# A change to a kernel

A Trainium2 kernel in raw Bass. Each change is traced through the code before it is run; then its result is given, and at the end why.

## The inputs

From the reference program:

~~~python
D_MODEL = 1024
BATCH = 1
SEQ = 256
DEPTH = 1
CHUNK = 64
N_META = 16
Q_BLOCK = 128
SB_HEADS = 8
SB_HEAD_DIM = 64
SB_WIDTH = SB_HEADS * SB_HEAD_DIM
MLA_HEADS = 8
MLA_Q_LORA = 384
MLA_KV_LORA = 256
MLA_NOPE = 64
MLA_ROPE = 32
MLA_V = 64
MLA_WIDTH = MLA_HEADS * MLA_V
ROPE_THETA = 10000.0
N_BRANCH = 2
IN_COLS = 3 * SB_WIDTH + MLA_Q_LORA + MLA_KV_LORA + MLA_ROPE + N_BRANCH * D_MODEL
D_FF = 2816
EPS = 1e-6
NEG_INF = -1e30
PAD_CHUNK_ID = 2 ** 30
N_HEADS = 8
HEAD_DIM = 64
ATTN_WIDTH = N_HEADS * HEAD_DIM
CONV_WIDTH = D_MODEL // 2
CONV_KERNEL = 31
N_EXPERTS = 32
TOP_K = 4
D_EXPERT = D_MODEL
SWIGLU_LIMIT = 7.0
SWIGLU_ALPHA = 1.702
MOE_BLOCK = 128
RMS_EPS = 1e-5
LN_EPS = 1e-5
N_MOD = 6
COL_SIZES = (CONV_WIDTH, CONV_WIDTH,
             ATTN_WIDTH, ATTN_WIDTH, ATTN_WIDTH,
             N_HEADS,
             D_MODEL, D_MODEL)
IN_COLS_2 = sum(COL_SIZES)
_drawn_inputs = setup_inputs
def setup_inputs(seed=0):
    out = dict(first_inputs(seed))
    for name, value in second_inputs(seed + 1).items():
        if name != "x":
            out[name + "_2"] = value
    return out
def setup_inputs(seed=0):
    import zlib
    import numpy as np
    out = dict(_drawn_inputs(seed))
    spreads = {}
    factors = {'ffn1_pre_g': 3.162,
     'ffn1_post_g': 4.167,
     'mix_pre_g': 2.759,
     'b_gate': 7.509,
     'q_norm_g': 8.0,
     'kv_norm_g': 8.0,
     'mix_post_g': 3.677,
     'ffn2_pre_g': 5.335,
     'ffn2_post_g': 7.506,
     'b_ada_2': 3.853,
     'norm1_g_2': 8.0,
     'conv_b_2': 55.12,
     'conv_ln_g_2': 38.978,
     'conv_ln_b_2': 64.0,
     'norm2_g_2': 3.195,
     'b_router_2': 29.313,
     'b_exp_in_2': 23.69,
     'b_exp_out_2': 64.0}
    for name, (base, spread) in spreads.items():
        noise = np.random.default_rng([zlib.crc32(name.encode()), seed]).standard_normal(out[name].shape)
        drawn = base * np.exp(spread * noise) if base else spread * noise
        out[name] = __import__('jax').numpy.asarray(drawn.astype(out[name].dtype))
    for name, factor in factors.items():
        out[name] = (out[name] * factor).astype(out[name].dtype)
    return out
~~~

## The kernel

This version passes the check below. Parts that the changes do not touch are left out, as marked.

~~~python
import concourse.bass as bass
from concourse import mybir
from concourse.alu_op_type import AluOpType as ALU
from contextlib import ExitStack
import numpy as np
P = 128
D = 1024
KD = D // P
SEQ = 256
META = 16
TOK = SEQ + META
FF = 2816
NF = FF // P
HEADS = 8
# ... lines 15 to 26 left out
BLK = 16
# ... lines 28 to 86 left out
CONST = {}
# ... lines 88 to 92 left out
        CONST[name] = (at, n)
        at += n
    return at
NCONST = _const_columns()
# ... lines 97 to 120 left out
    put("cos", np.tile(np.concatenate([np.cos(ang), np.cos(ang)]), (4, 1)))
    put("sin", np.tile(np.concatenate([-np.sin(ang), np.sin(ang)]), (4, 1)))
# ... lines 123 to 130 left out
def build(nc, xT_in, stream, ada, c_in, cols_in, const_in, w_exp_in, w_exp_out, b_exp, out):
# ... lines 132 to 138 left out
    with ctx:
        def sb(name, shape, dt=f32):
            return ctx.enter_context(nc.sbuf_tensor(name, shape, dt))
        def sem(name):
            return ctx.enter_context(nc.semaphore(name))
# ... lines 144 to 167 left out
        cst = sb("cst", [P, NCONST])
# ... lines 169 to 175 left out
        bank = [ctx.enter_context(nc.psum_tensor(f"bank{i}", [P, 512], f32)) for i in range(8)]
        def const(name, lo=0, hi=None, rows=P):
            at, n = CONST[name]
            return cst[0:rows, at + lo:at + (n if hi is None else hi)]
        def vec(name, i=0, n=1, rows=P):
            at, _ = COLS[name]
            return col[0:rows, at + i:at + i + n]
# ... lines 183 to 232 left out
        lat = a.take(7, TOK)
# ... lines 234 to 237 left out
        lat_sq = arena[:, a.at:a.at + 5 * TOK].rearrange("p (a b) -> p a b", a=5)
        graw = a.take(16, SEQ)
        uq = a.take(8, SEQ)
        kn = a.take(4, TOK)
        v2 = a.take(3, 512)
        t_e = a.take(2, 640)
# ... lines 244 to 251 stand in the diff
        y_area_at = ring_at + (SLOTS - 1) * PIECE * 4
        y_hi, y_lo = [at_place(f"y_sb_{n}", [P, 4, SEQ], f32r, over=y_area_at + i * 4096)[0]
                      for i, n in enumerate(("hi", "lo"))]
        sb_at = arena_at + 7 * TOK * 4
        yy_hi, yy_lo = [at_place(f"y_mla_{n}", [P, 4, SEQ], f32r, over=sb_at + i * 4096)[0]
                        for i, n in enumerate(("hi", "lo"))]
# ... lines 258 to 271 left out
        lfn = a.take(2, HEADS)
# ... lines 273 to 288 left out
        dead = CONST["cap"][0]
        y2 = cst[:, dead:dead + 4 * SEQ].rearrange("p (a b) -> p a b", a=4)
        assert dead + 4 * SEQ <= CONST["sel"][0]
# ... lines 292 to 296 left out
        S = a.take(2, SLOT_TOK)
# ... lines 298 to 307 left out
        gl, gs, hm = (cst[:, dead + 512 * i:dead + 512 * i + 512] for i in range(3))
# ... lines 309 to 344 left out
        dve_chain = sem("dve_chain")
# ... lines 346 to 364 left out
        AT = {
# ... lines 366 to 372 left out
            proj: bases(("lat", 7), ("qk", 8), ("v", 1), ("uq", 8), ("ukv", 5), ("gates", 16), ("o1", 8),
# ... lines 374 to 385 left out
        hid_split = sem("hid_split")
        w_high = sem("w_high")
        w_split = sem("w_split_pool")
        w_lower = sem("w_lower_dve")
        down_ready = sem("down_ready")
        down_out = sem("down_out")
# ... lines 392 to 397 stand in the diff
        la_ready = sem("la_ready")
        cap_done = sem("cap_done")
        at_done = sem("at_done")
        av_done = sem("av_done")
        y_out = sem("y_out")
        y_part = {n: sem(f"y_lower_{n}") for n in ("sb", "mla")}
        soft = {k: {n: sem(f"{n}_{k}") for n in ("scores", "maxed", "exped", "normed", "pt", "pt_v", "pt_a",
# ... lines 405 to 411 stand in the diff
        conv_out = sem("conv_out")
        logf_ready = sem("logf_ready")
        logf_t = sem("logf_t")
        logf_n = sem("logf_n")
        f_sums = sem("f_sums")
        f_out = sem("f_out")
# ... lines 418 to 456 left out
        def real(x):
            return x[:, META:TOK]
        block = ctx.enter_context(nc.Block())
        @block.sync
        def _(sp):
# ... lines 462 to 469 left out
            for p in range(DENSE):
# ... lines 471 to 478 left out
                if p == 3:
                    sp.dma_start(cst[:, NFIRST:], const_in[:, NFIRST:]).then_inc(const_rest, 16)
# ... lines 481 to 536 left out
        def _(pe):
# ... lines 538 to 558 left out
            def ffn(f, at, lo):
                w = TOK - lo
                base = f * NF
                def first_tiles():
# ... lines 563 to 565 left out
                    for k in range(KD):
                        pe.wait_ge(x_split, AT[x_split]["f2_pre"] + k + 1)
                        for j in range(2):
                            for g in range(2):
                                c0 = (g * KD + k) * P
# ... lines 571 to 577 left out
                def up_tile(j, piece, hid_at, first=False):
                    pe.wait_ge(w_lower, piece)
                    pe.wait_ge(hid_ready, hid_at)
                    for g in range(2):
                        for k in range(KD):
                            c0 = (g * KD + k) * P
# ... lines 584 to 601 left out
                for m in range(KD):
                    pe.wait_ge(down_out, f * KD + m + 1)
                    for k in range(NF):
                        p, c0 = at_block // BLK, at_block % BLK * P
# ... lines 606 to 695 left out
            for i in range(4, 7):
                pe.wait_ge(evac["lat"], (i - 3) if i < 6 else 5)
                tile(cur, bank[i % 2][:, 0:TOK], lambda k: split_x(k, 0, TOK), KD, proj)
            for i in range(8):
                if i >= 2:
                    pe.wait_ge(evac["qk"], i - 1)
                lo = META if i < 4 else 0
                tile(cur, bank[2 + i % 2][:, 0:TOK - lo], lambda k: split_x(k, lo, TOK), KD, proj)
            pe.wait_ge(evac["lat"], 7)
            v_parts = ((META, P), (META + P, P), (0, META))
            natural(cur, KD, [(bank[4 + t][0:n, :], lambda k, c0=c0, n=n: split_x(k, c0, c0 + n))
                              for t, (c0, n) in enumerate(v_parts)], proj)
# ... lines 708 to 714 left out
            for i in range(8):
                if i >= 2:
                    pe.wait_ge(evac["uq"], i - 1)
                tile(cur, bank[2 + i % 2][:, 0:SEQ], lambda k: lat[:, k, META:TOK], 3, proj)
            pe.wait_ge(n_out, AT[n_out]["ckv"] + 2)
            for i in range(4):
                if i >= 2:
                    pe.wait_ge(evac["ukv"], i - 1)
                tile(cur, bank[i % 2][:, 0:TOK], lambda k: lat[:, 3 + k, :], 2, proj)
            pe.wait_ge(evac["v"], 3)
            natural(cur, 2, [(bank[4 + t][0:n, :], lambda k, c0=c0, n=n: lat[:, 3 + k, c0:c0 + n])
                             for t, (c0, n) in enumerate(v_parts)], proj)
            pe.wait_ge(evac["uq"], 8)
            pe.wait_ge(evac["ukv"], 7)
            def gate_tile(i, which):
                if i >= 2:
                    pe.wait_ge(evac[which], i - 1)
                tile(cur, bank[6 + i % 2][:, 0:SEQ], lambda k: split_x(k, META, TOK) if which == "gates"
                     else split_x(k, 0, SEQ), KD, proj)
            def gate_half(i, part):
                if part == 0 and i >= 2:
                    pe.wait_ge(evac["gates"], i - 1)
                for k in range(part * KD // 2, (part + 1) * KD // 2):
                    _, parts, back = cur.take()
                    begin, last = three(bank[6 + i % 2][:, 0:SEQ], *parts, *split_x(k, META, TOK), k == 0, k == KD - 1)
# ... lines 740 to 744 left out
            def rows(x, j, n=64):
                return x[64 * j:64 * j + n]
            def z(h):
# ... lines 748 to 752 left out
                kk, qq = rows(sb_k[:, m, :], j), rows(sb_q[:, m, :], j)
                mm(X[:, 0:256], kk[:, META:META + P], qq, start=True, stop=False, tile_position=pos,
                   skip_group_check=True)
                mm(X[:, 256:384], kk[:, META + P:TOK], qq[:, P:SEQ], start=False, stop=False, tile_position=pos,
                   skip_group_check=True)
                mm(Y[0:META, 0:256], kk[:, 0:META], qq, start=True, stop=False, tile_position=pos,
                   skip_group_check=True).then_inc(z_ready, 1)
            def suffix(h):
                pe.wait_ge(sp_done, h + 1)
                X, Y, sp_ = bank[h % 2], bank[2 + h % 2], t_sp[:, h % 2, :]
                tri, no = const("neg_tri_ge"), const("neg_ones")
                kw = dict(start=False, skip_group_check=True)
# ... lines 765 to 767 left out
                mm(Y[0:META, 0:256], no[:, 0:META], sp_[:, 0:256], stop=False, **kw)
                mm(Y[0:META, 128:256], no[:, 0:META], sp_[:, 256:384], stop=False, **kw)
                mm(Y[0:META, 0:256], const("neg_tri_ge", 0, META, META), sp_[0:META, 384:640], stop=True,
                   **kw).then_inc(la_ready, 1)
            def pv(h, v, ready, parts):
# ... lines 773 to 775 left out
                for n, (vt, n_rows, ap, lo) in enumerate(parts):
                    last = mm(o[:, lo:SEQ], v[0:n_rows, vt, 64 * h:64 * h + 64], ap,
                              start=(n == 0), stop=(n == len(parts) - 1), tile_position=pos,
                              skip_group_check=True)
                last.then_inc(ready, 1)
            def av(h):
# ... lines 782 to 785 left out
                pv(h, sb_v, av_done,
                   ((0, P, t[:, 0:256], 0), (1, P, t[:, 256:384], P), (2, META, t[0:META, 384:640], 0)))
            gi = 0
            z(0)
            for h in range(HEADS):
                gate_half(gi, 0)
                if h + 1 < HEADS:
# ... lines 793 to 795 left out
                gi += 1
                if h:
                    av(h - 1)
            av(HEADS - 1)
            def scores_mla(h):
                m, j = h // 2, h % 2
                if h >= 2:
# ... lines 803 to 818 stand in the diff
                pe.wait_ge(s["normed"], h + 1)
                if h:
                    pe.wait_ge(s["pt_v"], h)
                    if kind == "mla":
                        pe.wait_ge(s["pt_a"], h)
                for o, i in parts:
                    last = nc.tensor.transpose(o, i, const("ident"))
                last.then_inc(s["pt"], 1)
            def pt_mla(h):
                p = p_sb[:, h % 2, :]
                b2, b3 = bank[2], bank[3]
                transposes("mla", h, p, ((b3[0:META, 0:P], p[:, 0:META]), (b2[:, 0:P], p[:, META:144]),
                                         (b3[0:META, P:256], p[:, 144:160]), (b2[:, P:256], p[:, 160:288]),
                                         (b2[:, 256:384], p[:, 288:416])))
            def pv_mla(h):
# ... lines 834 to 841 left out
                pv(h, v2, s["pv"],
                   ((0, P, t[:, 0:256], 0), (1, P, t[:, 256:384], P), (2, META, t[0:META, 384:640], 0)))
            scores_mla(0)
            for h in range(HEADS):
                gate_half(gi, 0)
                if h + 1 < HEADS:
# ... lines 848 to 853 left out
            pv_mla(HEADS - 1)
# ... lines 855 to 875 left out
            ffn(1, FFN2_AT, META)
# ... lines 877 to 888 left out
            for k in range(KD):
                last = mm(bank[6][0:HEADS, 0:SEQ], vec("w_f", k * HEADS, HEADS), x_mix2[:, k, :],
                          start=(k == 0), stop=(k == KD - 1))
            last.then_inc(proj, 1)
            kw = dict(skip_group_check=True)
# ... lines 894 to 915 left out
            def scores_fa(h):
# ... lines 917 to 919 left out
                Bk = bank[h % 2]
                q_, k_ = rows(q2[:, m, :], j), rows(k2[:, m, :], j)
                for t, (c0, n) in enumerate(((0, P), (P, SEQ))):
                    mm(Bk[:, c0:c0 + n], q_[:, t * P:t * P + P], k_[:, 0:n], start=True, stop=False,
                       tile_position=(64 * j, 0), skip_group_check=True)
                    mm(Bk[:, c0:c0 + n], const("sel", h * P, h * P + P, HEADS), neg_f[0:8, 0:n],
                       start=False, stop=False, skip_group_check=True)
                    last = mm(Bk[:, c0 + n - P:c0 + n], ident_b[:, :], causal_b[:, :],
                              start=False, stop=True, skip_group_check=True)
# ... lines 929 to 1023 left out
            def first(e, ks):
                for k in ks:
                    pe.wait_ge(in_place, e * SLOTS + (k + 1))
                    for gu in range(2):
                        for j, pos, pr in halves:
                            c0 = gu * D + j * 512
# ... lines 1030 to 1072 left out
            with pe.Fori(0, n_blocks) as g:
                e = pe.value_load(block_i[0:1, bass.ds(g, 1)], min_val=0, max_val=E - 1)
                pe.wait_ge(m_oh1, g + 1)
                for gu in range(2):
                    for j, pos, pr in halves:
                        c0 = gu * D + j * 512
# ... lines 1079 to 1106 left out
                for k in range(KD):
# ... lines 1108 to 1110 left out
                    for j, pos, pr in halves:
                        c0 = (k % 2) * D + j * 512
# ... lines 1113 to 1124 left out
        def _(act):
            A = nc.scalar.activation
            act.dma_start(cst[:, 0:NFIRST], const_in[:, 0:NFIRST]).then_inc(const_sem, 16)
# ... lines 1128 to 1140 left out
            def squares(n, tiles, src, after=None, first=0):
                for m in range(tiles):
# ... lines 1143 to 1152 left out
            def split_piece(p, it=None):
# ... lines 1154 to 1157 left out
                A(w_hi[:, BUF[p], :], ring[:, p % RING, :], ACT.Copy).then_inc(w_high, 1)
            def split_input(n, x, width, lo=0):
                for m in range(KD):
                    act.wait_ge(n_out, AT[n_out][n] + m + 1)
                    A(x_hi[:, m, lo:lo + width], x[:, m, 0:width], ACT.Copy).then_inc(x_high, 1)
# ... lines 1163 to 1170 left out
            def ffn(f, at, w):
# ... lines 1172 to 1187 left out
                for i in range(NF, FFN_PIECES):
                    split_piece(at + i + 2)
                    while m < KD and (m + 1) * NF <= (i - NF + 1) * BLK:
# ... lines 1191 to 1193 left out
                        A(nrm[:, m, 0:w], b, ACT.Copy).then_inc(down_out, 1)
# ... lines 1195 to 1215 left out
            for i in range(7):
                two_ahead(i, MIX1_AT, MIX1_AT + MIX1_PROJ - 1)
                act.wait_ge(proj, AT[proj]["lat"] + i + 1)
                A(lat[:, i, :], bank[i if i < 4 else i % 2][:, 0:TOK], ACT.Copy).then_inc(evac["lat"], 1)
            act.wait_ge(evac["lat"], 5)
            for i in range(8):
                two_ahead(7 + i, MIX1_AT, MIX1_AT + MIX1_PROJ - 1)
                act.wait_ge(proj, AT[proj]["qk"] + i + 1)
                if i < 4:
                    A(sb_q[:, i, :], bank[2 + i % 2][:, 0:SEQ], ACT.Copy, scale=0.125).then_inc(evac["qk"], 1)
                else:
                    A(sb_k[:, i - 4, :], bank[2 + i % 2][:, 0:TOK], ACT.Copy).then_inc(evac["qk"], 1)
                if i == 2:
                    for m in range(5):
                        lo = META if m < 3 else 0
                        A(lat_sq[:, m, 0:TOK - lo], lat[:, m, lo:TOK], ACT.Square).then_inc(n_sq, 1)
# ... lines 1232 to 1235 left out
            act.wait_ge(proj, AT[proj]["v"] + 1)
            for t, n in enumerate((P, P, META)):
                A(sb_v[0:n, t, :], bank[4 + t][0:n, :], ACT.Copy).then_inc(evac["v"], 1)
            for i in range(8):
                act.wait_ge(proj, AT[proj]["uq"] + i + 1)
                A(uq[:, i, :], bank[2 + i % 2][:, 0:SEQ], ACT.Copy).then_inc(evac["uq"], 1)
# ... lines 1242 to 1248 stand in the diff
            def gate_evac(i, which):
                act.wait_ge(proj, AT[proj][which] + i + 1)
                if which == "gates":
                    A(graw[:, i, :], bank[6 + i % 2][:, 0:SEQ], ACT.Identity,
                      bias=vec("b_gate", i)).then_inc(evac[which], 1)
                else:
                    A(graw2[:, i, :], bank[6 + i % 2][:, 0:SEQ], ACT.Copy).then_inc(evac[which], 1)
            def open_gates(which, gr, tiles=range(KD)):
                use(ACT.Sigmoid)
                act.wait_ge(evac[which], 16)
                for m in tiles:
                    A(gr[:, m, :], gr[:, m, :], ACT.Sigmoid)
                    A(gr[:, 8 + m, :], gr[:, 8 + m, :], ACT.Sigmoid).then_inc(gates_ready, 1)
            def softplus_part(h):
# ... lines 1263 to 1265 left out
                link(A(e_[0:META, 384:640], Y[0:META, 0:256], ACT.Abs))
                for func, kw in ((ACT.Exp, dict(scale=-1.0)), (ACT.Ln, dict(bias=const("one")))):
                    A(e_[:, 0:384], e_[:, 0:384], func, **kw)
                    kw = dict(kw, bias=const("one", rows=META)) if "bias" in kw else kw
                    last = A(e_[0:META, 384:640], e_[0:META, 384:640], func, **kw)
# ... lines 1271 to 1273 left out
            def attend_exp(h):
# ... lines 1275 to 1280 left out
                A(t[0:META, 384:640], Y[0:META, 0:256], ACT.Exp)
                A(t[:, 0:128], e_[:, 0:128], ACT.Exp)
                A(t[:, 256:384], e_[:, 256:384], ACT.Exp).then_inc(at_done, 1)
            def y_evac(h, dst, ready, done, upper=None):
                if h >= 0 and h % 2:
                    act.wait_ge(ready, h + 1)
                    m = h // 2
                    last = A(dst[:, m, :], bank[4 + m % 2][:, 0:SEQ], ACT.Copy)
                    if upper is not None:
                        last = A(upper[:, 4 + m, :], bank[4 + m % 2][:, 0:SEQ], ACT.Copy)
# ... lines 1291 to 1295 left out
            for h in range(HEADS):
                if h + 1 < HEADS:
# ... lines 1298 to 1302 left out
            y_evac(HEADS - 1, y_hi, av_done, y_out)
# ... lines 1304 to 1311 left out
            for h in range(HEADS):
                if h + 1 < HEADS:
# ... lines 1314 to 1319 left out
                A(pt_sb[0:META, h % 2, 384:640], bank[3][0:META, 0:256], ACT.Copy)\
                    .then_inc(soft["mla"]["pt_a"], 1)
                y_evac(h - 1, yy_hi, soft["mla"]["pv"], soft["mla"]["y"])
            y_evac(HEADS - 1, yy_hi, soft["mla"]["pv"], soft["mla"]["y"])
# ... lines 1324 to 1326 left out
            for m in range(KD):
# ... lines 1328 to 1330 left out
                A(x_hi[:, m, 0:SEQ], x_out1[:, m, :], ACT.Copy).then_inc(x_high, 1)
            for m in range(KD):
# ... lines 1333 to 1340 left out
                A(mix_o[:, m, :], b, ACT.Copy).then_inc(evac["w1"], 1)
# ... lines 1342 to 1344 left out
            split_input("f2_pre", x_all, SEQ, META)
# ... lines 1346 to 1367 left out
            link(A(lf[0:8, :], bank[6][0:8, 0:SEQ], ACT.Identity, bias=vec("b_forget", rows=8)))
            link(A(lft[0:8, :], lf[0:8, :], ACT.Abs))
            link(A(lft[0:8, :], lft[0:8, :], ACT.Exp, scale=-1.0))
            A(lft[0:8, :], lft[0:8, :], ACT.Ln, bias=const("one", rows=8)).then_inc(evac["f"], 1)
            for i in range(8):
                two_ahead(i, MIX2_AT + CT, DENSE)
                if i == 4:
                    act.wait_ge(logf_t, 1)
                    A(lfn[:, :, :].rearrange("p a b -> p (a b)"), bank[2][:, 0:16], ACT.Copy).then_inc(logf_n, 1)
                act.wait_ge(proj, AT[proj]["qk2"] + i + 1)
                b = bank[4 + i % 2][:, 0:SEQ]
                if i < 4:
                    A(q2[:, i, :], b, ACT.Copy, scale=0.125).then_inc(evac["qk2"], 1)
                else:
                    A(k2[:, i - 4, :], b, ACT.Copy).then_inc(evac["qk2"], 1)
            act.wait_ge(f_sums, 1)
            A(neg_f[0:8, :], bank[2][0:8, 256:512], ACT.Copy, scale=-1.0).then_inc(f_out, 1)
# ... lines 1385 to 1387 left out
            for t in range(2):
                A(w2v[:, t, :], bank[t][:, :], ACT.Copy).then_inc(evac["v2"], 1)
            def exp_fa(h):
# ... lines 1391 to 1393 left out
                b_, i = bank[h % 2], h % 2
                A(p2[:, i, 0:P], b_[:, 0:P], ACT.Exp, bias=smx[:, i, 0:1], accum_out=ssum[:, i, 0:1])
                A(p2[:, i, P:384], b_[:, P:384], ACT.Exp, bias=smx[:, i, 1:2],
                  accum_out=ssum[:, i, 1:2]).then_inc(soft["fa"]["exped"], 1)
            def high_conv():
                for m in range(CT):
                    act.wait_ge(conv_out, m + 1)
                    A(o_hi[:, m, :], cv[:, m, :], ACT.Copy).then_inc(o_high, 1)
            exp_fa(0)
            for h in range(HEADS):
                if h + 1 < HEADS:
# ... lines 1405 to 1418 left out
                if h == HEADS - 1:
# ... lines 1420 to 1424 left out
                A(pt2[:, h % 2, :], bank[2][:, 0:384], ACT.Copy).then_inc(soft["fa"]["pt_v"], 1)
                y_evac(h - 1, y2, soft["fa"]["pv"], soft["fa"]["y"], o_hi)
            y_evac(HEADS - 1, y2, soft["fa"]["pv"], soft["fa"]["y"], o_hi)
            at_piece = MIX2_AT + CT + 6 + HEADS
# ... lines 1429 to 1432 left out
            for m in range(KD):
# ... lines 1434 to 1436 left out
                A(x_hi[:, m, 0:SEQ], x_out2[:, m, :], ACT.Copy).then_inc(x_high, 1)
# ... lines 1438 to 1445 left out
            for t in range(2):
                for c in range(2):
                    A(h2n[:, t, c * 512:c * 512 + 512], bank[2 + 2 * t + c][:, :], ACT.Copy)\
# ... lines 1449 to 1454 left out
            A(xg, bank[7][:, :], ACT.Copy).then_inc(m_xg, 1)
            act.wait_ge(m_xt, 1)
            A(xT[:, :, :, :].rearrange("p a b c -> p (a b c)"), bank[1][:, :], ACT.Copy).then_inc(m_xts, 1)
# ... lines 1458 to 1460 left out
            with act.Fori(0, n_blocks) as g:
# ... lines 1462 to 1465 left out
                A(xg, bank[0][:, :], ACT.Copy).then_inc(m_xg, 1)
                act.wait_ge(m_hmt, g + 1)
                A(hmT[:, :, :, :].rearrange("p a b c -> p (a b c)"), bank[4][:, :], ACT.Copy, scale=1 / 1.702)\
# ... lines 1469 to 1471 left out
                A(ST[:, :, :].rearrange("p a b -> p (a b)"), bank[0][:, 0:256], ACT.Copy).then_inc(m_sts, 1)
                act.wait_ge(m_y, g + 1)
                A(ye, bank[5][:, :], ACT.Copy).then_inc(m_ys, 1)
            use("natural_log_exp_and_others")
            for n, m in enumerate(FIN_ORDER):
                act.wait_ge(fin_x, n + 1)
                A(sq[:, n, 0:SEQ], fin[:, m, :], ACT.Square).then_inc(n_sq, 1)
            root("final", SEQ, D, "eps2")
# ... lines 1480 to 1485 stand in the diff
                    nc.gpsimd.tensor_tensor(w_lo[:, BUF[p], c:c + REST_COLS], ring[:, p % RING, c:c + REST_COLS],
                                            w_hi[:, BUF[p], c:c + REST_COLS].bitcast(f32),
                                            ALU.subtract).then_inc(w_split, 1)
            for j in range(SLOTS):
                pool.wait_ge(slot_in[j], loaded[j] + 16)
                pool.sem_inc(in_place, 1)
# ... lines 1492 to 1507 left out
        def _(dve):
            V = nc.vector
# ... lines 1510 to 1514 left out
            def mark(ins):
                seen[0] += 1
                ins.then_inc(dve_chain, 1)
            def settle():
                dve.wait_ge(dve_chain, seen[0])
# ... lines 1520 to 1525 left out
            tt = V.tensor_tensor
# ... lines 1527 to 1531 left out
            def rest(p):
                dve.wait_ge(w_high, ORDER[p] + 1)
                tt(w_lo[:, BUF[p], :], ring[:, p % RING, :], w_hi[:, BUF[p], :].bitcast(f32), ALU.subtract)\
# ... lines 1535 to 1538 left out
            def normed(n, tiles, src, gain, dst, then=lambda m: None):
                dve.wait_ge(n_rs, AT[n_rs][n] + 1)
                for m in range(tiles):
# ... lines 1542 to 1545 left out
                then(tiles - 1)
            def residual(n, src, gain, into, upd):
                dve.wait_ge(n_rs, AT[n_rs][n] + 1)
                at = seen[0]
                def add(m):
                    dve.wait_ge(dve_chain, at + m + 1)
                    tt(into(m), into(m), src(m), ALU.add).then_inc(upd, 1)
                for m in range(KD):
                    s = src(m)
                    mark(stt(s, s, gain(m), rstd[:, 0:s.shape[1]], ALU.mult, ALU.mult))
                    if m:
                        add(m - 1)
                add(KD - 1)
            def lower(n, x, width, lo=0):
                def of(m):
                    dve.wait_ge(x_high, AT[x_split][n] + m + 1)
                    tt(x_lo[:, m, lo:lo + width], x[:, m, 0:width], x_hi[:, m, lo:lo + width].bitcast(f32),
                       ALU.subtract).then_inc(x_split, 1)
                return of
            def add_squares(n, m, width, squares=sq):
# ... lines 1566 to 1571 left out
                last = tt(s, s, squares[:, m - 1, 0:width], ALU.add)
# ... lines 1573 to 1583 left out
            def ada_tile(n):
# ... lines 1585 to 1587 left out
                V.tensor_tensor_reduce(out=ada_t, in0=ada_w[:, n % 2, :], in1=c_all, scale=1.0, scalar=0.0,
                                       op0=ALU.mult, op1=ALU.add,
                                       accum_out=mod[:, n:n + 1]).then_inc(ada_used, 1)
            def ffn(f, at, w):
                base = f * NF
                def hidden(j):
# ... lines 1594 to 1596 left out
                    tt(hid[:, 0:w], sig[:, i, 0:w], bank[2 * i + 1][:, 0:w], ALU.mult).then_inc(hid_ready, 1)
# ... lines 1598 to 1601 left out
                    tt(lo, hid[:, 0:w], hi.bitcast(f32), ALU.subtract).then_inc(hid_split, 1)
# ... lines 1603 to 1621 left out
            def split_bias(n):
                three, mid, low = slice(0, 3 * E), slice(E, 2 * E), slice(2 * E, 3 * E)
# ... lines 1624 to 1626 left out
                if n == 1:
                    link(tt(b_raw[three, :], b_raw[three, :], bias[three, :], ALU.subtract))
                if n in (2, 3):
                    rows = mid if n == 2 else low
                    link(V.tensor_copy(bias[rows, :], b_raw[rows, :]))
                if n == 4:
                    link(tt(b_raw[low, :], b_raw[low, :], bias[low, :], ALU.subtract))
# ... lines 1634 to 1643 left out
            rest(MIX1_GATES[0])
            normed("cq", 3, lambda m: lat[:, m, META:TOK], lambda m: vec("q_g", m), lambda m: lat[:, m, META:TOK])
            normed("ckv", 2, lambda m: lat[:, 3 + m, :], lambda m: vec("kv_g", m), lambda m: lat[:, 3 + m, :])
            rest(MIX1_GATES[1])
            dve.wait_ge(const_rest, 16)
            mark(tt(lat[:, 5, :], lat[:, 5, :], const("cos"), ALU.mult))
            mark(tt(lat[:, 6, :], lat[:, 6, :], const("sin"), ALU.mult))
# ... lines 1651 to 1661 stand in the diff
                tt(lo[:, m, :], bank[4 + m % 2][:, 0:SEQ], hi[:, m, :].bitcast(f32), ALU.subtract)\
                    .then_inc(y_part[n], 1)
            def softplus(h):
                dve.wait_ge(e_done, h + 1)
                X, Y = bank[h % 2], bank[2 + h % 2]
                e_, s = t_e[:, h % 2, :], t_sp[:, h % 2, :]
                mark(stt(s[:, 0:384], X[:, 0:384], 0.0, e_[:, 0:384], ALU.max, ALU.add))
                mark(stt(s[0:META, 384:640], Y[0:META, 0:256], 0.0, e_[0:META, 384:640], ALU.max, ALU.add))
                settle()
                tt(s[:, 0:128], s[:, 0:128], const("strict"), ALU.mult)
                tt(s[:, 256:384], s[:, 256:384], const("strict"), ALU.mult).then_inc(sp_done, 1)
            def cap_diagonal(h):
                dve.wait_ge(la_ready, h + 1)
                X, e_ = bank[h % 2], t_e[:, h % 2, :]
                tt(e_[:, 0:128], X[:, 0:128], const("cap"), ALU.min)
                tt(e_[:, 256:384], X[:, 256:384], const("cap"), ALU.min).then_inc(cap_done, 1)
            softplus(0)
            for h in range(HEADS):
                if h + 1 < HEADS:
# ... lines 1681 to 1694 left out
            def soft_max(kind, h, p, split):
# ... lines 1696 to 1698 left out
                settle()
                ts(smx[:, i, :], smx[:, i, :], -1.0, None, ALU.mult).then_inc(soft[kind]["maxed"], 1)
            def mla_scores(h):
# ... lines 1702 to 1704 left out
                link(stt(p_sb[:, h % 2, :], bank[h % 2][:, 0:416], MLA_SCALE, const("mla_mask"),
                         ALU.mult, ALU.add))
                soft_max("mla", h, p_sb, 144)
            dve.wait_ge(av_done, HEADS)
            mla_scores(0)
            for h in range(HEADS):
                soft_norm("mla", h, p_sb, 144)
                if h + 1 < HEADS:
# ... lines 1713 to 1723 left out
            def gated(n, gr, tmp, to, then=lambda m: None):
                for m in range(KD):
# ... lines 1726 to 1730 left out
                    mark(tt(tmp[:, 0, :], bank[b0][:, 0:SEQ], gr[:, m, :], ALU.mult))
                    mark(tt(tmp[:, 1, :], bank[b0 + 1][:, 0:SEQ], gr[:, 8 + m, :], ALU.mult))
                    settle()
                    tt(to[:, m, 0:SEQ], tmp[:, 0, :], tmp[:, 1, :], ALU.add).then_inc(evac[n], 1)
# ... lines 1735 to 1743 left out
            for p, tiles in ((MIX1_OUT[5], (1,)), (MIX1_OUT[6], (2,)), (MIX1_OUT[7], (3,)), (FFN2_AT, (4, 5)),
                             (FFN2_AT + 1, (6,))):
                rest(p)
                for m in tiles:
# ... lines 1748 to 1751 left out
            normed("f2_pre", KD, lambda m: real(res[:, m, :]), lambda m: vec("f2_pre", m),
                   lambda m: x_all[:, m, 0:SEQ], lower("f2_pre", x_all, SEQ, META))
# ... lines 1754 to 1756 left out
            link(tt(mod, mod, vec("b_ada", 0, 48), ALU.add))
            link(ts(g1s, mod[:, 8:16], 1.0, None, ALU.add))
            link(ts(g2s, mod[:, 32:40], 1.0, None, ALU.add))
            mark(tt(g1s, g1s, vec("n1_g", 0, 8), ALU.mult))
            mark(tt(g2s, g2s, vec("n2_g", 0, 8), ALU.mult))
# ... lines 1762 to 1767 left out
            def shifted_lower(m):
                dve.wait_ge(x_high, AT[x_split]["n1"] + m + 1)
                stt(x_lo[:, m, 0:SEQ], x_mix2[:, m, :], mod[:, m:m + 1], x_hi[:, m, 0:SEQ].bitcast(f32),
                    ALU.add, ALU.subtract).then_inc(x_split, 1)
# ... lines 1772 to 1782 left out
            def conv_taps(n):
                for _ in range(n):
# ... lines 1785 to 1793 left out
                    else:
# ... lines 1795 to 1797 left out
                        else:
                            stt(cv[:, m, :], x, w, conv_acc[m], ALU.mult, ALU.add).then_inc(conv_done, 1)
                    tap_end[m] = seen[0]
            conv_taps(EARLY_TAPS)
            def fa_max(h):
                dve.wait_ge(soft["fa"]["scores"], h + 1)
                b_, i = bank[h % 2], h % 2
                V.reduce_max(smx[:, i, 0:1], b_[:, 0:P], AX.X, negate=True).then_inc(soft["fa"]["maxed"], 1)
                V.reduce_max(smx[:, i, 1:2], b_[:, P:384], AX.X, negate=True).then_inc(soft["fa"]["maxed"], 1)
            def centre_conv():
                dve.wait_ge(conv_done, CT)
                dve.wait_ge(n_sum, AT[n_sum]["ln_mean"] + 1)
                for m in range(CT):
                    stt(cv[:, m, :], bank[3][:, 0:SEQ], -1.0 / 512, cv[:, m, :], ALU.mult, ALU.add)                        .then_inc(ln_in, 1)
            def scale_conv():
# ... lines 1813 to 1817 left out
                for m in range(CT):
                    dve.wait_ge(dve_chain, at + m + 1)
                    ts(cv[:, m, :], cv[:, m, :], vec("ln_g", m), vec("ln_b", m), ALU.mult, ALU.add)                        .then_inc(n_out, 1)
            def silu_conv():
                for m in range(CT):
                    dve.wait_ge(ln_sigmoid, m + 1)
                    tt(cv[:, m, :], cv[:, m, :], conv_s[:, m, :], ALU.mult).then_inc(conv_out, 1)
                for m in range(CT):
                    dve.wait_ge(o_high, m + 1)
                    tt(o_lo[:, m, :], cv[:, m, :], o_hi[:, m, :].bitcast(f32), ALU.subtract).then_inc(conv_split, 1)
            def lower_y(m):
                dve.wait_ge(soft["fa"]["y"], m + 1)
                tt(o_lo[:, 4 + m, :], y2[:, m, :], o_hi[:, 4 + m, :].bitcast(f32), ALU.subtract).then_inc(o_split, 1)
# ... lines 1831 to 1915 left out
            settle()
# ... lines 1917 to 1921 left out
            def where(g):
                at_ = dve.value_load(block_i[0:1, bass.ds(g, 1)], min_val=0, max_val=E - 1)
                e_ = dve.value_load(order_i[0:1, bass.ds(at_, 1)], min_val=0, max_val=E - 1)
                b_ = dve.value_load(block_i[0:1, bass.ds(g + width, 1)], min_val=0, max_val=3)
                return e_, b_
            def slots(b_):
                return cst[:, bass.ds(b_ * SLOT_TOK + CONST["iota"][0], SLOT_TOK)]
            def select(e_, b_):
                for t in range(2):
                    last = V.tensor_scalar(S[:, t, :], slots(b_), slot[:, t, bass.ds(e_, 1)], None, ALU.is_equal)
                return last
            def one_hot(to, e_):
                return V.tensor_scalar(to[0:3 * E, :], const("ones", 0, SLOT_TOK, 3 * E),
                                       cst[0:3 * E, bass.ds(e_ + CONST["eye3"][0], 1)], None, ALU.mult)
            def add_up(r, banks=(6, 7)):
                for j in range(2):
                    a_ = acc[:, 4 * j + 2 * r:4 * j + 2 * r + 2, :]
                    last = tt(a_, a_, bank[banks[j]][:, :].rearrange("p (a b) -> p a b", a=2), ALU.add)
# ... lines 1940 to 1946 left out
            settle()
# ... lines 1948 to 1952 left out
            settle()
# ... lines 1954 to 1959 left out
            with dve.Fori(0, n_blocks) as g:
# ... lines 1961 to 1977 left out
                stt(hm, ul, 1.0, gs, ALU.add, ALU.mult).then_inc(m_hm, 1)
# ... lines 1979 to 1983 left out
            for r in range(2):
# ... lines 1985 to 1988 left out
                for m in FIN_ORDER[4 * r:4 * r + 4]:
                    stt(fin[:, m, :], acc[:, m, :], mod[:, 40 + m:41 + m], real(res[:, m, :]),
                        ALU.mult, ALU.add).then_inc(fin_x, 1)
# ... lines 1992 to 1996 left out
def block_stream(mats):
    parts = []
    for w, kind in mats:
        k, n = w.shape
        if kind == "tiles":
            parts.append(w.reshape(k // P, P, n // P, P).transpose(1, 2, 0, 3).reshape(P, -1))
        else:
            parts.append(w.reshape(k // P, P, n).transpose(1, 0, 2).reshape(P, -1))
    s = np.concatenate(parts, axis=1)
    return s.reshape(P, -1, PIECE).transpose(1, 0, 2)
def interleave(a, b):
    k = a.shape[0]
    return np.stack([a.reshape(k, -1, P), b.reshape(k, -1, P)], axis=2).reshape(k, -1)
def column(v):
    return np.asarray(v).reshape(-1, P).T
def kernel(**inputs):
# ... lines 2013 to 2016 left out
    at = np.cumsum([0, 512, 512, 512, 384, 256, 32, 2048])
    sq_, sk_, sv_, cq_, ckv_, kr_, gt_ = [w_in[:, at[i]:at[i + 1]] for i in range(7)]
    def swap(w):
        return np.concatenate([w[..., 16:], w[..., :16]], axis=-1)
    uq = x["w_uq"][0]
    ukv = x["w_ukv"][0]
# ... lines 2023 to 2030 stand in the diff
    at = np.cumsum([0, 512, 512, 512, 512, 512, 8, 1024, 1024])
    val, gat, q2, k2, v2, wf, gc, ga = [w2[:, at[i]:at[i + 1]] for i in range(8)]
    mix2 = block_stream([
        (np.concatenate([interleave(val, gat), q2, k2], axis=1), "tiles"), (v2, "rows"),
        (np.concatenate([gc, ga], axis=1), "tiles"),
        (interleave(x["w_conv_out_2"][0], x["w_attn_out_2"][0]), "tiles"), (x["w_out_2"][0], "tiles")])
    def ffn(n):
        return block_stream([(interleave(x[f"{n}_w_gate"][0], x[f"{n}_w_up"][0]), "tiles"),
                             (x[f"{n}_w_down"][0], "tiles")])
    stream = np.ascontiguousarray(np.concatenate([ffn("ffn1"), mix1, ffn("ffn2"), mix2]))
    cols = {
# ... lines 2042 to 2047 left out
        "conv_w": x["conv_w_2"][0].reshape(CONV_K, CT, P).transpose(2, 1, 0).reshape(P, -1),
        "w_f": wf.reshape(KD, P, HEADS).transpose(1, 0, 2).reshape(P, -1),
        "w_router": x["w_router_2"][0].reshape(KD, P, E).transpose(1, 0, 2).reshape(P, -1),
        "b_router": np.tile(x["b_router_2"], (P, 1)),
        "b_forget": np.concatenate([x["b_forget_2"][0], np.zeros(P - HEADS, np.float32)])[:, None],
    }
    arrays = {
        "xT_in": np.ascontiguousarray(np.concatenate([x["meta_tokens"], x["x"][0]]).T),
        "stream": stream,
        "ada": np.ascontiguousarray(x["w_ada_2"][0].T.reshape(48, P, D)),
        "c_in": np.ascontiguousarray(x["c_2"][0]),
        "cols_in": np.ascontiguousarray(np.concatenate([cols[k] for k in COLS], axis=1)),
        "const_in": shape_constants(),
        "w_exp_in": np.ascontiguousarray(
            x["w_exp_in_2"][0].reshape(E, 4, 2, P, 2 * D).transpose(0, 1, 3, 2, 4)).reshape(E * 4, P, 4 * D),
        "w_exp_out": np.ascontiguousarray(
            x["w_exp_out_2"][0].reshape(E, 2, 4, P, D).transpose(0, 1, 3, 2, 4)).reshape(E * 2, P, 4 * D),
        "b_exp": np.ascontiguousarray(np.concatenate([x["b_exp_in_2"][0], x["b_exp_out_2"][0]], axis=1)),
# ... lines 2066 to 2073 left out
~~~

## The check

Each version is built for the chip and then run in the instruction-level simulator with its race detector on. The run must end, and the outputs must be finite and agree with the reference within bounds. A version can fail by a data race, a semaphore race, a deadlock, NaN or inf, wrong values, a read of memory that it has not written, or a refusal by the build. The simulator fills memory that was never written with NaN and refuses most reads of bytes that still belong to an earlier tile. The race detector takes semaphore waits and drains, with what follows from them, as order. Queue order serves between TensorE's matmuls and transposes, except in the row-tile case below; on another engine it does not order a compute instruction's write after an earlier compute instruction's read, whatever the distance. It also counts as data races, when nothing orders them, two engines on one PSUM bank and 32-partition quadrant, reads included; two matmuls from different row tiles of one tiling mode into one bank and quadrant; and two Pool instructions in which different Q7 cores both read or both write the same 16 partitions, the cores being counted from each operand's start partition. A wait on an engine's compute instruction covers its earlier compute instructions. Most reads of SBUF or PSUM bytes last written under another tensor's name are refused, padding included.

## Change 1, to the kernel above

~~~diff
--- before.py
+++ after.py
@@ -244,8 +244,10 @@
         t_sp = a.take(2, 640)
         spare = ring[:, RING + SPLIT_BUFS - 1, :]
         t_a = spare[:, 0:1280].rearrange("p (a b) -> p a b", a=2)
-        qr = uq[:, 4:6, :]
         kr = lat[:, 5, :]
+        k_odd = [lat[:, i, :] for i in (0, 1, 2, 6)]
+        uq_pair = uq.rearrange("p (a b) n -> p a b n", b=2)
+        turned = t_sp[:, :, :].rearrange("p a b -> p (a b)")[:, 0:4 * SEQ].rearrange("p (a b) -> p a b", a=4)
         a2 = Area(arena, a.at - 2560)
         p_sb = a2.take(2, 416)
         pt_sb = a2.take(2, 640)
@@ -392,6 +394,7 @@
         evac = {n: sem(f"evac_{n}") for n in ("lat", "qk", "v", "uq", "ukv", "gates", "o1", "w1",
                                               "conv", "qk2", "v2", "f", "gates2", "o2", "w2")}
         roped = sem("roped")
+        k_whole = sem("k_whole")
         z_ready = sem("z_ready")
         e_done = sem("e_done")
         sp_done = sem("sp_done")
@@ -405,7 +408,6 @@
                                                  "pv", "y")} for k in ("mla", "fa")}
         gates_ready = sem("gates_ready")
         conv_sig = sem("conv_sig")
-        conv_in = sem("conv_in")
         conv_done = sem("conv_done")
         ln_in = sem("ln_in")
         ln_sigmoid = sem("ln_sigmoid")
@@ -803,16 +805,13 @@
                     pe.wait_ge(soft["mla"]["maxed"], h - 1)
                 if h == 0:
                     pe.wait_ge(at_done, HEADS)
-                    pe.wait_ge(roped, 2)
+                    pe.wait_ge(roped, 3)
+                    pe.wait_ge(k_whole, 1)
                 Bk = bank[h % 2]
-                r, g = h // 4, 32 * (h % 4)
-                qn_, kn_ = rows(uq[:, m, :], j), rows(kn[:, m, :], j)
-                qr_, kr_ = qr[g:g + 32, r, :], kr[g:g + 32, :]
+                k_ = k_odd[m] if j else kn[:, m, :]
                 for t, (c0, n) in enumerate(((0, 144), (144, TOK))):
-                    mm(Bk[:, c0:c0 + n], qn_[:, t * P:t * P + P], kn_[:, 0:n], start=True, stop=False,
-                       tile_position=(64 * j, 0), skip_group_check=True)
-                    last = mm(Bk[:, c0:c0 + n], qr_[:, t * P:t * P + P], kr_[:, 0:n], start=False, stop=True,
-                              tile_position=(g, 0), skip_group_check=True)
+                    last = mm(Bk[:, c0:c0 + n], uq[:, h, t * P:t * P + P], k_[:, 0:n], start=True, stop=True,
+                              skip_group_check=True)
                 last.then_inc(soft["mla"]["scores"], 1)
             def transposes(kind, h, p, parts):
                 s = soft[kind]
@@ -1242,7 +1241,10 @@
             split_piece(MIX1_GATES[1])
             for i in range(4):
                 act.wait_ge(proj, AT[proj]["ukv"] + i + 1)
-                A(kn[:, i, :], bank[i % 2][:, 0:TOK], ACT.Copy).then_inc(evac["ukv"], 1)
+                if i == 3:
+                    act.wait_ge(roped, 1)
+                A(kn[0:64, i, :], bank[i % 2][0:64, 0:TOK], ACT.Copy)
+                A(k_odd[i][64:P, :], bank[i % 2][64:P, 0:TOK], ACT.Copy).then_inc(evac["ukv"], 1)
             act.wait_ge(proj, AT[proj]["ukv"] + 5)
             for t, n in enumerate((P, P, META)):
                 A(v2[0:n, t, :], bank[4 + t][0:n, :], ACT.Copy).then_inc(evac["ukv"], 1)
@@ -1480,6 +1482,14 @@
         @block.gpsimd
         def _(pool):
             loaded = [16 * ROUNDS if s < RING else 0 for s in range(SLOTS)]
+            pool.wait_ge(evac["uq"], 8)
+            nc.gpsimd.memset(kn[96:P, :, :], 0.0)
+            nc.gpsimd.memset(lat[0:32, 0:3, :], 0.0)
+            pool.wait_ge(roped, 1)
+            nc.gpsimd.memset(lat[0:32, 6, :], 0.0)
+            nc.gpsimd.tensor_copy(kn[64:96, :, :], kr[64:96, :].unsqueeze(1).to_broadcast([32, 4, TOK]))
+            nc.gpsimd.tensor_copy(lat[32:64, 0:3, :], kr[32:64, :].unsqueeze(1).to_broadcast([32, 3, TOK]))
+            nc.gpsimd.tensor_copy(lat[32:64, 6, :], kr[32:64, :]).then_inc(k_whole, 1)
             for p in POOL_PIECES:
                 pool.wait_ge(w_high, ORDER[p] + 1)
                 for c in range(0, PIECE, REST_COLS):
@@ -1651,11 +1661,14 @@
             settle()
             tt(lat[:, 5, :], lat[:, 5, :], lat[:, 6, :], ALU.add).then_inc(roped, 1)
             dve.wait_ge(evac["uq"], 8)
-            for m in range(2):
-                mark(tt(uq[:, 4 + m, :], uq[:, 4 + m, :], const("cos", META), ALU.mult))
-                mark(tt(uq[:, 6 + m, :], uq[:, 6 + m, :], const("sin", META), ALU.mult))
-            settle()
-            tt(uq[:, 4:6, :], uq[:, 4:6, :], uq[:, 6:8, :], ALU.add).then_inc(roped, 1)
+            for b_, rope, swapped in ((0, 64, 96), (1, 32, 0)):
+                on, off = slice(rope, rope + 32), slice(swapped, swapped + 32)
+                trig = [cst[r, CONST[n][0] + META:CONST[n][0] + TOK].unsqueeze(1).to_broadcast([32, 4, SEQ])
+                        for n, r in (("cos", on), ("sin", off))]
+                mark(tt(turned[on, :, :], uq_pair[off, :, b_, :], trig[1], ALU.mult))
+                mark(tt(uq_pair[on, :, b_, :], uq_pair[on, :, b_, :], trig[0], ALU.mult))
+                settle()
+                tt(uq_pair[on, :, b_, :], uq_pair[on, :, b_, :], turned[on, :, :], ALU.add).then_inc(roped, 1)
             def lower_y1(n, m):
                 hi, lo, done = (y_hi, y_lo, y_out) if n == "sb" else (yy_hi, yy_lo, soft["mla"]["y"])
                 dve.wait_ge(done, m + 1)
@@ -2023,8 +2036,9 @@
     krs = np.tile(kr_, (1, 4)), np.tile(swap(kr_), (1, 4))
     mix1 = block_stream([
         (np.concatenate([cq_, ckv_, krs[0], krs[1], sq_, sk_], axis=1), "tiles"), (sv_, "rows"),
-        (np.concatenate([uq[..., :64].reshape(384, 512), uq[..., 64:].reshape(384, 256),
-                         swap(uq[..., 64:]).reshape(384, 256)], axis=1), "tiles"),
+        (np.concatenate([a[:, h] for h in range(HEADS) for a in
+                         ((uq[..., :64], uq[..., 64:], swap(uq[..., 64:])) if h % 2 == 0 else
+                          (swap(uq[..., 64:]), uq[..., 64:], uq[..., :64]))], axis=1), "tiles"),
         (ukv[..., :64].reshape(256, 512), "tiles"), (ukv[..., 64:].reshape(256, 512), "rows"),
         (gt_, "tiles"), (interleave(x["w_sb_o"][0], x["w_mla_o"][0]), "tiles"), (x["w_out"][0], "tiles")])
     w2 = x["w_in_2"][0]
~~~

### Trace

1. Hunks in order.
 - Views: `qr` goes. `k_odd` is `lat` tiles 0, 1, 2, 6; `uq_pair` views `uq`; `turned` is the first 1024 of the 1280 columns of `t_sp`.
 - `k_whole` is added and `conv_in` removed.
 - `scores_mla`: `roped` 3 and `k_whole` 1 are awaited; one matmul per query tile into `bank[h % 2]`, columns 0:144 and 144:416.
 - ACT: the `ukv` evacuation splits into `kn` rows 0:64 and `k_odd[i]` rows 64:128; `i == 3` waits `roped` 1.
 - Pool: three memsets and three copies into `kn` and `lat`, ahead of the `POOL_PIECES` loop.
 - DVE: the query rotation is done per parity through `turned`; `roped` ends at 3.
 - Host: the `w_uq` columns are reordered into one 128-column tile per head.

2. Do the layouts match? Each head gives 64 + 32 + 32 = 128 columns, so 8 tiles, as `uq` has. An even head has nope in rows 0:64, rope in 64:96, swapped in 96:128. Its key `kn[:, m, :]` has nope in 0:64, `kr` in 64:96, zeros in 96:128. An odd head has swapped in 0:32, rope in 32:64, nope in 64:128; `k_odd[m]` has zeros, `kr`, nope in the same rows. `ukv` tile i carries heads 2i and 2i+1, and m = h // 2. For h = 0, 5, 7 the keys are `kn[:, 0]`, `lat` 2 and `lat` 6. The swapped rows meet zeros. The values agree.

3. Are all key bytes written before scores? ACT writes 0:64 of `kn` and 64:128 of the odd tiles; PE already has `pe.wait_ge(evac["ukv"], 7)`. Pool fills the remaining halves, and the `.then_inc(k_whole, 1)` on its last copy is awaited at h = 0; a wait covers earlier instructions of that engine. Every row has a writer, and PE waits for both writers.

4. Does anything overwrite live `lat` tiles? Tiles 0:3 feed the `uq` matmuls. Pool waits `evac["uq"]` 8, which ACT raises after all eight. ACT writes `k_odd[0]` only after the first `ukv` tile, which PE issues after the `uq` ones. Tiles 3 and 4, still needed by the `v` product, are not written. Tile 6 is read by the DVE add that raises `roped` 1; both ACT at i = 3 and Pool wait for it. `yy_hi` begins at `7 * TOK * 4`, just past `lat`. Closed.

5. Pool legality: all operands are SBUF. Written pieces are `kn` 96:128, `lat` 0:32, `kn` 64:96, `lat` 32:64, all disjoint from one another and from ACT's rows. The two reads of `kr[32:64]` start at the same partition, so the same cores read the same rows. Could Pool's wait for `evac["uq"]` hold up an earlier piece that PE needs? The members of `POOL_PIECES` are left out, so no claim rests on it.

6. DVE operands: for b_ = 0, `uq_pair[96:128]` times the sine rows 96:128 goes to `turned[64:96]`. Both SBUF inputs start in one quadrant, as the Trainium skill's VectorE page asks. The table repeats every 32 rows, so row i of the sine meets row i of the swapped half. The sum reads `uq_pair[64:96]` and `turned[64:96]`, again one quadrant. For b_ = 1, the product reads quadrant 0 and the sum reads quadrant 1, each pair together.

7. PSUM: the second `start=True` clears the written bits of the same bank, but neither product accumulates later, so nothing is lost. Every product now spans all rows, so no row tiles mix in the bank.

8. Inside the rotation: each pass marks two products, then `settle()` covers them before the sum. The second pass writes `turned[32:64]`, apart from the first pass's `turned[64:96]`, and its settle also covers the first sum. The second sum increments only `roped`, to 3, and no settle follows it.

9. Who next writes the bytes behind `turned`? They belong to `t_sp`. Flat columns 0:640 are `t_sp[:, 0]` and 640:1024 the start of `t_sp[:, 1]`. The final sum reads partitions 32:64, columns 0:1024. After it come only function definitions, then `softplus(0)`, whose first write is `mark(stt(s[:, 0:384], ...))` with s = `t_sp[:, 0, :]`, on all 128 partitions. That overwrites `turned[32:64]` columns 0:384 on the same engine as the earlier read. By the check's rule, queue order does not order a write after an earlier read outside TensorE, so a wait is needed.

10. Does `dve.wait_ge(e_done, 1)` carry that order? `e_done` comes from ACT's softplus work after `z_ready`, which PE raises in `z(0)`. For cover, PE or ACT would have to have waited on the last sum. Its only signal is `roped` 3, and the printed wait for that value is in `scores_mla(0)`, reached after `av(HEADS - 1)`. ACT and Pool wait only for `roped` 1, an earlier instruction. PE's `evac["uq"]` and `evac["ukv"]` waits come from ACT. The first gate products' `w_lower` work was issued by DVE at `rest(MIX1_GATES[0])` and `rest(MIX1_GATES[1])`, before the rotation. `z` has lead lines left out, but the diff does not alter them and the earlier code never raised `roped` above 2, so a wait for 3 cannot be there.

11. Does the settle inside `softplus(0)` help? It comes after both `stt` writes. The settle of pass b_ = 1 precedes the last sum. The conflicting pair stays unordered. The former code rotated in place within `uq` and never touched `t_sp` here, so this hazard arrives with `turned`.

12. Forecast: layouts, Pool fills and `lat` reuse close. What remains is the last rotation sum reading `turned[32:64]` against the first `softplus(0)` write to `t_sp`, unordered on every schedule by the printed lines. Values would probably be right; the race detector should report it as a data race. The unseen `POOL_PIECES` order is a lesser doubt.

Verdict before the run: it fails with a data race (chance of passing: 14 in 100).

### Result

The version failed with a data race.

~~~text
RaceCondition: Single-core race (core 0)
WRITE(arena_53) without proper synchronization with prior op READ(arena_53) which is DVE instruction #247, but this WRITE is only synchronized with DVE instructions through #246.
Prior Instruction I-8299 : DVE TensorTensor wait:S[dve_chain]>=21 out=[dt.float32@arena_53_set+550576:[[16896, 32], [512, 4], [1, 256]]] in=[dt.float32@arena_53_set+550576:[[16896, 32], [512, 4], [1, 256]], dt.float32@arena_53_set+556272:[[16896, 32], [1, 1024]]] op=AluOpType.add  update:S[roped]++1
Current Instruction I-8301 : DVE TensorScalarPtr wait:S[e_done]>=1 out=[dt.float32@arena_53_set+15600:[[16896, 128], [1, 384]]] in=[dt.float32@bank0_set:[[512, 128], [1, 384]], 0, dt.float32@arena_53_set+14320:[[16896, 128], [1, 384]]] op0=AluOpType.max reverse0=False op1=AluOpType.add reverse1=False apply_transpose=False is_tensor_scalar_addr=False is_scalar_tensor_tensor=True is_tensor_tensor_scan=False negate_second_output=False  update:S[dve_chain]++1
~~~

## Trying a fix

Steps 9 to 11 found this: I-8299 (#247) is the sum reading `turned[32:64]`, I-8301 the first `softplus(0)` write at `t_sp`, ordered only through #246. DVE needs a wait on that sum; its own signal, `roped` at 3, supplies it without another semaphore or buffer.

~~~diff
--- before.py
+++ after.py
@@ -1670,4 +1670,5 @@
                 settle()
                 tt(uq_pair[on, :, b_, :], uq_pair[on, :, b_, :], turned[on, :, :], ALU.add).then_inc(roped, 1)
+            dve.wait_ge(roped, 3)
             def lower_y1(n, m):
                 hi, lo, done = (y_hi, y_lo, y_out) if n == "sb" else (yy_hi, yy_lo, soft["mla"]["y"])
~~~

The three sums raise `roped` to exactly 3, all issued before the wait, so it cannot block DVE on later work. It covers both passes' reads of `turned` before `softplus(0)`. The counts awaited by ACT, Pool and PE stay the same. A second fault could still appear in the new Pool fills or in left-out later users of `lat`; the printed waits close the known cases, so this risk is moderate. Chance of passing: 82 in 100.

The patched version passed the check.

The pass confirms that waiting for the third `roped` increment orders the last read of `turned` before `softplus(0)`; the patched version was not run on a chip. The patch cures the fault and keeps the whole change. It gives up only the freedom of DVE's later instructions to start before that sum ends. Only function definitions stand between the wait and `softplus(0)`, so the same wait directly before that call would give the same program.

## Why change 1 failed

The check's rule decides the case: outside TensorE, queue order does not order a write after an earlier read, so the second instruction needs a wait that covers the first. The former code rotated in place in `uq`, so the `softplus` write had no such reader before it.

The runs do not show whether a chip would be harmed. The Trainium skill's PSUM page calls the VectorE queue strict FIFO, and its VectorE page warns of a stale read after a write, while the pair here is a write after a read.

The trace in hindsight. The forecast was right; steps 9 and 10 decided it, and step 11 rightly ruled out both settles. Step 4's placing of `yy_hi` just past `lat`, and step 10's remarks on `z` and `w_lower`, rest partly on left-out lines; the message bears out the conclusion of step 10. The patched version, which differs by one wait, settles the doubt about `POOL_PIECES` and the layouts, Pool fills and `lat` reuse for this check.

To carry over. When a change borrows a buffer as scratch, check that the next write of those bytes is ordered after the last read of the scratch by a wait or drain that covers that read, directly or through other engines. This holds even when both run on one engine, unless that engine is TensorE.
